# Hidden-activation transpose of the expert blocks moved from TensorE to 32×32 VectorE transposes, with a new row order for the down weights

A Trainium2 kernel in raw Bass, reviewed for correctness before it was run.

## The reference

~~~python
import math
import jax, jax.numpy as jnp
from jax import lax
import numpy as np
D_MODEL = 1024
BATCH = 1
SEQ = 512
DEPTH = 1
CHUNK = 64
Q_BLOCK = 128
D_PLE = 256
EPS = 1e-6
RET_HEADS = 4
RET_DK = 128
RET_DV = 128
RET_QK_WIDTH = RET_HEADS * RET_DK
RET_WIDTH = RET_HEADS * RET_DV
DIFF_HEADS = 4
DIFF_DH = 64
DIFF_DV = 2 * DIFF_DH
DIFF_QK_WIDTH = DIFF_HEADS * 2 * DIFF_DH
DIFF_WIDTH = DIFF_HEADS * DIFF_DV
MIX_WIDTH = RET_WIDTH + DIFF_WIDTH
IN_SPLITS = (RET_QK_WIDTH, RET_QK_WIDTH, RET_WIDTH, RET_WIDTH, DIFF_QK_WIDTH, DIFF_QK_WIDTH, DIFF_WIDTH)
IN_COLS = sum(IN_SPLITS)
N_GROUPS = 4
EXPERTS_PER_GROUP = 4
N_EXPERTS = N_GROUPS * EXPERTS_PER_GROUP
TOP_K_INNER = 2
D_EXPERT = 512
kernel_name = "hybrid_retention_diffattn_hmoe_ple"
def rmsnorm(x, g):
    xf = x.astype(jnp.float32)
    y = xf * lax.rsqrt(jnp.mean(xf * xf, axis=-1, keepdims=True) + EPS)
    return (y * g.astype(jnp.float32)).astype(x.dtype)
def retention(q, k, v, g):
    B, S, _ = q.shape
    nc = S // CHUNK
    dt = q.dtype
    f32 = jnp.float32
    def to_chunks(t, d):
        return t.astype(f32).reshape(B, nc, CHUNK, RET_HEADS, d).transpose(0, 1, 3, 2, 4)
    qc = to_chunks(q, RET_DK)
    kc = to_chunks(k, RET_DK) * (RET_DK ** -0.5)
    vc = to_chunks(v, RET_DV)
    log_g = jnp.log1p(-jnp.exp2(-5.0 - jnp.arange(RET_HEADS, dtype=f32)))
    pos = jnp.arange(CHUNK, dtype=f32)
    rel = pos[:, None] - pos[None, :]
    intra_decay = jnp.where(rel >= 0, jnp.exp(log_g[:, None, None] * jnp.maximum(rel, 0.0)), 0.0)
    q_decay = jnp.exp(log_g[:, None] * (pos + 1.0))
    k_decay = jnp.exp(log_g[:, None] * (CHUNK - 1.0 - pos))
    chunk_decay = jnp.exp(log_g * CHUNK)
    scores = jnp.einsum('bnhtd,bnhsd->bnhts', qc, kc) * intra_decay
    intra = jnp.einsum('bnhts,bnhse->bnhte', scores, vc)
    kv = jnp.einsum('bnhsd,bnhse->nbhde', kc * k_decay[:, :, None], vc)
    def step(state, kv_n):
        return chunk_decay[None, :, None, None] * state + kv_n, state
    _, prev = lax.scan(step, jnp.zeros((B, RET_HEADS, RET_DK, RET_DV), f32), kv)
    cross = jnp.einsum('bnhtd,nbhde->bnhte', qc * q_decay[:, :, None], prev)
    o = intra + cross
    o = o * lax.rsqrt(jnp.mean(o * o, axis=-1, keepdims=True) + EPS)
    o = o.transpose(0, 1, 3, 2, 4).reshape(B, S, RET_WIDTH)
    return (jax.nn.silu(g.astype(f32)) * o).astype(dt)
def diff_attention(q, k, v, lam, subln_g, lam_init):
    B, S, _ = q.shape
    nb = S // Q_BLOCK
    dt = q.dtype
    f32 = jnp.float32
    qh = q.astype(f32).reshape(B, S, DIFF_HEADS, 2, DIFF_DH) * (DIFF_DH ** -0.5)
    kh = k.astype(f32).reshape(B, S, DIFF_HEADS, 2, DIFF_DH)
    vh = v.astype(f32).reshape(B, S, DIFF_HEADS, DIFF_DV)
    qb = qh.reshape(B, nb, Q_BLOCK, DIFF_HEADS, 2, DIFF_DH).transpose(1, 0, 2, 3, 4, 5)
    slopes = jnp.exp2(-8.0 * jnp.arange(1, DIFF_HEADS + 1, dtype=f32) / DIFF_HEADS)
    key_pos = jnp.arange(S)
    def block(args):
        q_blk, start = args
        q_pos = start + jnp.arange(Q_BLOCK)
        s = jnp.einsum('bqhcd,bkhcd->bchqk', q_blk, kh)
        dist = jnp.abs(q_pos[:, None] - key_pos[None, :]).astype(f32)
        allowed = (key_pos[None, :] // CHUNK) <= (q_pos[:, None] // CHUNK)
        s = jnp.where(allowed, s - slopes[:, None, None] * dist, -jnp.inf)
        a = jax.nn.softmax(s, axis=-1)
        w = a[:, 0] - lam * a[:, 1]
        return jnp.einsum('bhqk,bkhe->bqhe', w, vh)
    o = lax.map(block, (qb, jnp.arange(nb) * Q_BLOCK))
    o = o.transpose(1, 0, 2, 3, 4).reshape(B, S, DIFF_HEADS, DIFF_DV)
    o = o * lax.rsqrt(jnp.mean(o * o, axis=-1, keepdims=True) + EPS) * subln_g.astype(f32)
    o = o * (1.0 - lam_init)
    return o.reshape(B, S, DIFF_WIDTH).astype(dt)
def hierarchical_moe(h, w_rg, b_rg, w_re, b_re, w_gate, w_up, w_down):
    B, S, D = h.shape
    f32 = jnp.float32
    t = h.reshape(B * S, D)
    lg = (t @ w_rg).astype(f32) + b_rg.astype(f32)
    g_idx = jnp.argmax(lg, axis=-1)
    g_w = jnp.take_along_axis(jax.nn.softmax(lg, axis=-1), g_idx[:, None], axis=-1)
    le = ((t @ w_re).astype(f32) + b_re.astype(f32)).reshape(-1, N_GROUPS, EXPERTS_PER_GROUP)
    le_sel = jnp.take_along_axis(le, g_idx[:, None, None], axis=1)[:, 0]
    top_v, top_i = lax.top_k(le_sel, TOP_K_INNER)
    top_w = jax.nn.softmax(top_v, axis=-1) * g_w
    w_in_group = jnp.sum(jax.nn.one_hot(top_i, EXPERTS_PER_GROUP, dtype=f32) * top_w[..., None], axis=1)
    combine = jax.nn.one_hot(g_idx, N_GROUPS, dtype=f32)[:, :, None] * w_in_group[:, None, :]
    combine = combine.reshape(-1, N_EXPERTS).astype(h.dtype)
    out = jnp.zeros_like(t)
    for gi in range(N_GROUPS):
        sl = slice(gi * EXPERTS_PER_GROUP, (gi + 1) * EXPERTS_PER_GROUP)
        hid = jax.nn.silu(jnp.einsum('td,edf->etf', t, w_gate[sl])) * jnp.einsum('td,edf->etf', t, w_up[sl])
        hid = hid * combine[:, sl].T[:, :, None]
        out = out + jnp.einsum('etf,efd->td', hid, w_down[sl])
    return out.reshape(B, S, D)
def setup_inputs(seed: int = 0) -> dict:
    key = jax.random.key(seed)
    ks = jax.random.split(key, 24)
    f32 = jnp.float32
    nrm = lambda k, shape, s: jax.random.normal(k, shape, f32) * s
    gain = lambda k, shape: 1.0 + 0.01 * jax.random.normal(k, shape, f32)
    return {
        "x": nrm(ks[0], (BATCH, SEQ, D_MODEL), 1.0),
        "p": nrm(ks[1], (DEPTH, BATCH, SEQ, D_PLE), 1.0),
        "norm_mix": gain(ks[2], (DEPTH, D_MODEL)),
        "w_in": nrm(ks[3], (DEPTH, D_MODEL, IN_COLS), D_MODEL ** -0.5),
        "lam_q1": nrm(ks[4], (DEPTH, DIFF_DH), 0.1),
        "lam_k1": nrm(ks[5], (DEPTH, DIFF_DH), 0.1),
        "lam_q2": nrm(ks[6], (DEPTH, DIFF_DH), 0.1),
        "lam_k2": nrm(ks[7], (DEPTH, DIFF_DH), 0.1),
        "diff_subln": gain(ks[8], (DEPTH, DIFF_DV)),
        "w_out": nrm(ks[9], (DEPTH, MIX_WIDTH, D_MODEL), MIX_WIDTH ** -0.5),
        "norm_ffn": gain(ks[10], (DEPTH, D_MODEL)),
        "w_router_group": nrm(ks[11], (DEPTH, D_MODEL, N_GROUPS), D_MODEL ** -0.5),
        "b_router_group": nrm(ks[12], (DEPTH, N_GROUPS), 0.01),
        "w_router_expert": nrm(ks[13], (DEPTH, D_MODEL, N_EXPERTS), D_MODEL ** -0.5),
        "b_router_expert": nrm(ks[14], (DEPTH, N_EXPERTS), 0.01),
        "w_gate": nrm(ks[15], (DEPTH, N_EXPERTS, D_MODEL, D_EXPERT), D_MODEL ** -0.5),
        "w_up": nrm(ks[16], (DEPTH, N_EXPERTS, D_MODEL, D_EXPERT), D_MODEL ** -0.5),
        "w_down": nrm(ks[17], (DEPTH, N_EXPERTS, D_EXPERT, D_MODEL), D_EXPERT ** -0.5),
        "norm_ple": gain(ks[18], (DEPTH, D_MODEL)),
        "w_ple_gate": nrm(ks[19], (DEPTH, D_MODEL, D_MODEL), D_MODEL ** -0.5),
        "w_ple_proj": nrm(ks[20], (DEPTH, D_PLE, D_MODEL), D_PLE ** -0.5),
        "norm_final": gain(ks[21], (D_MODEL,)),
    }
def reference(x, p, norm_mix, w_in, lam_q1, lam_k1, lam_q2, lam_k2, diff_subln, w_out,
              norm_ffn, w_router_group, b_router_group, w_router_expert, b_router_expert,
              w_gate, w_up, w_down, norm_ple, w_ple_gate, w_ple_proj, norm_final):
    f32 = jnp.float32
    for i in range(DEPTH):
        h = rmsnorm(x, norm_mix[i])
        proj = h @ w_in[i]
        rq, rk, rv, rg, dq, dk, dv = jnp.split(proj, np.cumsum(IN_SPLITS)[:-1].tolist(), axis=-1)
        lam_init = 0.8 - 0.6 * math.exp(-0.3 * i)
        lam = (jnp.exp(jnp.sum(lam_q1[i].astype(f32) * lam_k1[i].astype(f32)))
               - jnp.exp(jnp.sum(lam_q2[i].astype(f32) * lam_k2[i].astype(f32))) + lam_init)
        mix = jnp.concatenate([retention(rq, rk, rv, rg),
                               diff_attention(dq, dk, dv, lam, diff_subln[i], lam_init)], axis=-1)
        x = x + mix @ w_out[i]
        h = rmsnorm(x, norm_ffn[i])
        x = x + hierarchical_moe(h, w_router_group[i], b_router_group[i], w_router_expert[i],
                                 b_router_expert[i], w_gate[i], w_up[i], w_down[i])
        gate = jax.nn.sigmoid(rmsnorm(x, norm_ple[i]) @ w_ple_gate[i])
        x = x + gate * (p[i] @ w_ple_proj[i])
    return rmsnorm(x, norm_final)
_drawn_inputs = setup_inputs
def setup_inputs(seed=0):
    import zlib
    import numpy as np
    out = dict(_drawn_inputs(seed))
    spreads = {}
    factors = {'norm_mix': 3.078,
     'lam_k1': 3.126,
     'lam_q2': 3.169,
     'diff_subln': 8.0,
     'norm_ffn': 5.287,
     'b_router_group': 7.957,
     'b_router_expert': 5.427,
     'norm_ple': 8.0,
     'norm_final': 5.483}
    for name, (base, spread) in spreads.items():
        noise = np.random.default_rng([zlib.crc32(name.encode()), seed]).standard_normal(out[name].shape)
        drawn = base * np.exp(spread * noise) if base else spread * noise
        out[name] = __import__('jax').numpy.asarray(drawn.astype(out[name].dtype))
    for name, factor in factors.items():
        out[name] = (out[name] * factor).astype(out[name].dtype)
    return out
~~~

## The kernel before

This version passed the check below.

Parts that the change does not touch are left out, as marked.

~~~python
from contextlib import ExitStack
import numpy as np
import concourse.bass as bass
from concourse import mybir
F32 = mybir.dt.float32
F32R = mybir.dt.float32r
I32 = mybir.dt.int32
U32 = mybir.dt.uint32
ALU = mybir.AluOpType
ACT = mybir.ActivationFunctionType
X = mybir.AxisListType.X
P = 128
SEQ, D = 512, 1024
NT = SEQ // P
KD = D // P
CHUNK = 64
HEADS = 4
DK = 128
EPS = 1e-6
LAM_INIT = 0.2
D_PLE = 256
N_GROUPS, PER_GROUP, N_EXPERTS, D_EXPERT = 4, 4, 16, 512
TOP_K = 2
NR = N_GROUPS + N_EXPERTS
BLK = 64
GRP = 32
ROW_BUFS = 2
LOADS_0 = 8
LOADS_1 = 64
GROUP = 6
MAX_GROUPS = (TOP_K * SEQ - N_EXPERTS) // GRP + N_EXPERTS
MAX_BLOCKS = GROUP * (-(-(MAX_GROUPS // 2) // GROUP)) + 1
TABLE = MAX_BLOCKS + 3
SMALL = 2 * P + 4 + 64 + TABLE + 5 + P + 16 + 2 * TABLE
HALF = D // 2
N_PAIRS = TOP_K * SEQ
UC = 256
QKV = 512
PARTS = [3072, 2048, 2560, 0, 512, 1024, 1536]
DV, DQ, DKEY, RQ, RK, RV, RG = range(7)
IN_UNITS = 2 * len(PARTS)
OUT_UNITS = D // UC
UNITS = IN_UNITS + OUT_UNITS
NATURAL = (DV, RV, RG)
MASKED = -1e30
ROUND = 1.5 * 2.0 ** 23
ROUND_GRP = ROUND * GRP
ROUND_BLK = ROUND * BLK
RING = 3
PROJ_BANKS = 3
WARM_UP = 24
def unit_outs(u):
    return NT if u >= IN_UNITS or u // 2 in NATURAL else 2
def outs_before(u):
    return sum(unit_outs(v) for v in range(u))
def schedule():
    steps = []
    def outs(u, *js, split=True):
        steps.extend(("out", u, j) for j in js)
        if split and js[-1] == unit_outs(u) - 1:
            steps.append(("split", u + 2))
    for u in range(5):
# ... lines 63 to 108 left out
MIX_ROWS = [4, 5, 6, 7, 0, 1, 2, 3]
def over_blocks(engine, total, step, ahead=0, group=GROUP):
    with engine.Fori(0, (MAX_BLOCKS - 1) // group) as turn:
        def guarded(k):
            b = group * turn + (1 + k)
            with engine.If(b + ahead < total):
                step(b, k, turn)
                if k + 1 < group:
                    guarded(k + 1)
        guarded(0)
def shape_constants():
# ... lines 120 to 132 left out
    dst = np.broadcast_to(2 * (SEQ * k + P * i + tok - N_PAIRS), (P, TOP_K, NT))
    half = np.broadcast_to(s // BLK, (P, TABLE))
    small = np.concatenate([
        np.eye(P),
        (s < np.arange(P)[None, :]).astype(float),
        np.tile(np.arange(PER_GROUP), (P, 1)),
        np.tile(np.arange(2 * 32) * GRP, (P, 1)),
        np.tile(np.arange(TABLE) * BLK + ROUND_BLK, (P, 1)),
        np.tile(np.arange(RING, N_EXPERTS, RING), (P, 1)),
        np.tile(-(np.arange(P) % BLK), (P, 1)),
# ... lines 143 to 145 left out
    return decay.reshape(P, -1), bias.reshape(P, -1), small
def trunk(nc, x, p, norm_mix, w_in, lam_q1, lam_k1, lam_q2, lam_k2, diff_subln, w_out, norm_ffn,
          w_rg, b_rg, w_re, b_re, w_gate, w_up, w_down, norm_ple, w_ple_gate, w_ple_proj,
          norm_final, decay_tab, bias_tab, small_tab, out):
    ctx = ExitStack()
    with ctx:
        K = 1024
        base = -(-nc.sbuf_base // 32) * 32
        def at(name, kb, shape, dt=F32):
            return nc.alloc_sbuf_tensor_at(name, shape, dt, offset=base + int(kb * K))
        w_raw = [at(f"w_raw{i}", 8 * i, [P, KD, UC]) for i in range(2)]
        w_hi = [at(f"w_hi{i}", 16 + 8 * i, [P, KD, UC], F32R) for i in range(2)]
        w_lo = [at(f"w_lo{i}", 32 + 8 * i, [P, KD, UC], F32R) for i in range(2)]
        h2 = at("h2", 0, [P, NT, D])
        hT_hi = at("hT_hi", 48, [P, KD, SEQ], F32R)
        hT_lo = at("hT_lo", 108, [P, KD, SEQ], F32R)
        dkT = at("dkT", 64, [P, HEADS, SEQ])
        dv = at("dv", 72, [P, NT, QKV])
        mix_r = [at(f"mix_r{i}", 48 + 8 * i, [P, HEADS, SEQ], F32R) for i in range(2)]
        mix_d = [at(f"mix_d{i}", 64 + 8 * i, [P, HEADS, SEQ], F32R) for i in range(2)]
        ple = at("ple", 48, [P, NT, D])
        ple_proj = at("ple_proj", 32, [P, D_PLE // P, D])
        pT = at("pT", 72, [P, D_PLE // P, SEQ])
        p_sb = at("p_sb", 16, [P, NT, D_PLE])
        rows = [at(f"rows{i}", 64 + 2 * i, [P, D // 2]) for i in range(ROW_BUFS)]
        rowsT = at("rowsT", 68, [P, 4, 2, BLK])
        silu_g = at("silu_g", 70, [P, UC])
        hid = at("hid", 71, [P, UC])
        hidT = at("hidT", 72, [P, 2, 2, BLK])
        y_blk = [at(f"y_blk{i}", kb, [P, D // 2]) for i, kb in enumerate((73, 76, 101.25))]
        out_sb = at("out_sb", 76, [P, D])
        xr = at("xr", 80, [P, NT, D])
        small = at("small", 96, [P, SMALL])
        widths = [P, P, PER_GROUP, 2 * 32, TABLE, (N_EXPERTS - 1) // RING, P, 4 * NT, 2 * TABLE]
        starts = [sum(widths[:n]) for n in range(len(widths))]
        assert sum(widths) == SMALL
        (ident, tri, iota4, first_slots, blk_marks, iota_ring, minus_slot, pair_rows,
         row_offset) = [small[:, a:a + w] for a, w in zip(starts, widths)]
        subln_b = at("subln_b", 98.25, [P, P])
        ones = at("ones", 98.75, [P, P])
        gffn = at("gffn", 99.25, [P, D])
        w_r = at("w_r", 103.25, [P, KD, NR])
        cur = [104.0]
        def tiny(name, shape, dt=F32):
            n = int(np.prod(shape[1:])) * 4
            t = at(name, cur[0], shape, dt)
            cur[0] += -(-n // 32) * 32 / K
            assert cur[0] <= 107.75
            return t
        gffn_k = tiny("gffn_k", [P, KD])
        gple = tiny("gple", [P, KD])
        b_r = tiny("b_r", [P, NR])
        warm = tiny("warm", [P, 1])
        ssqh = tiny("ssqh", [P, 2 * HEADS, NT])
        rmsh = tiny("rmsh", [P, 2 * HEADS, NT])
        rstdh = tiny("rstdh", [P, 2 * HEADS, NT])
        eps = tiny("eps", [P, 1])
# ... lines 203 to 242 left out
        A = [at(f"A{i}", 180 + 4 * i, [P, 2, SEQ]) for i in range(2)]
        W = [at(f"W{i}", 188 + 0.5 * (i * (i + 1) // 2), [P, P * (i + 1)]) for i in range(NT)]
# ... lines 245 to 251 left out
        RING_AT = [107.75, 155.75, 0]
        ring_gu = [at(f"ring_gu{i}", RING_AT[i], [P, 2, KD, D_EXPERT]) for i in range(RING)]
        ring_dn = [at(f"ring_dn{i}", RING_AT[i] + 32, [P, D_EXPERT // P, D]) for i in range(RING)]
        x1T = [at(f"x1T{i}", 203.75 + i, [P, 2, P]) for i in range(2)]
        r0 = [76.0]
# ... lines 257 to 284 left out
        E = at("E", 42, [P, 2, NT, 4, 4])
# ... lines 286 to 288 left out
        nb_r = at("nb_r", 43.625, [P, 16])
        nb = at("nb", 43.75, [P, 1 + N_EXPERTS])
        one17 = at("one17", 43.875, [P, 1 + N_EXPERTS])
        cum = at("cum", 44, [P, 1 + N_EXPERTS])
        slots = at("slots", 44.25, [P, NT, 16])
        slot_e = at("slot_e", 44.5, [P, 2, NT, 16])
        slot_f = at("slot_f", 45, [P, 2, NT])
        blk_r = at("blk_r", 45.125, [P, 2 * NT])
        in_blk = at("in_blk", 45.25, [P, 2 * NT])
        blk_oh = at("blk_oh", 100.5, [P, 2 * NT, TABLE])
        blk_rows = at("blk_rows", 68, [P, 2, 2 * NT, TABLE])
        slot_oh = at("slot_oh", 203.75, [P, 2 * NT, P])
        grp_ge = at("grp_ge", 40, [1, 2 * MAX_BLOCKS, 16])
        grp_e = at("grp_e", 46, [1, 2 * MAX_BLOCKS])
        grp_rge = at("grp_rge", 43.25, [1, 2 * MAX_BLOCKS, 5])
        grp_q = at("grp_q", 46.25, [1, 2 * MAX_BLOCKS])
        code = [at(f"code{i}", 46.5 + 0.125 * i, [1, MAX_BLOCKS]) for i in range(2)]
        steps_f = at("steps_f", 45.75, [1, N_EXPERTS])
        steps_r = at("steps_r", 45.875, [1, N_EXPERTS])
        h2_rows = nc.dram_tensor("h2_rows", [2 * SEQ + 2, HALF], F32, kind="Internal").ap()
        y_rows = nc.dram_tensor("y_rows", [2 * N_PAIRS + 2, HALF], F32, kind="Internal").ap()
        bank = [ctx.enter_context(nc.psum_tensor(f"bank{i}", [P, 512], F32)) for i in range(8)]
        b_proj = [bank[0], bank[1], bank[7]]
        b_score = bank[2:6]
        b_o = bank[6]
        b_rank = bank[5]
        b_rows = [b_rank[:, P:P + TABLE], b_o[:, P:P + TABLE]]
        b_ple = [bank[0], bank[1], bank[7], bank[4]]
        b_gu, b_dn, b_xT, b_hT = bank[0], bank[1], bank[2], bank[3]
        b_gate = [bank[0:2], bank[6:8]]
        def sem(name):
            return ctx.enter_context(nc.semaphore(name))
        s_x = [sem(f"x_loaded{i}") for i in range(NT)]
        s_ident = sem("identity_loaded")
        s_gmix = sem("mix_gain_loaded")
        s_const = sem("constants_loaded")
        s_late = sem("late_constants_loaded")
        s_tab = sem("tables_loaded")
        s_lam = sem("lambda_vectors_loaded")
        s_raw = [sem(f"unit_loaded{i}") for i in range(2)]
        s_h2 = sem("h2_stored")
        s_gu = [[sem(f"gate_up_loaded{i}_{half}") for half in range(2)] for i in range(RING)]
        s_dn = [sem(f"down_loaded{i}") for i in range(RING)]
        s_pple = sem("ple_inputs_loaded")
        s_plegate = sem("ple_gate_loaded")
        s_rows = [sem(f"block_rows_loaded{i}") for i in range(ROW_BUFS)]
        s_ystored = sem("block_out_stored")
        s_gather = [sem(f"expert_rows_gathered{i}") for i in range(NT)]
        s_out = sem("out_stored")
        dve_chain = sem("dve_chain")
        act_chain = sem("act_chain")
        memsets = sem("memsets_done")
        column_ready = sem("table_column_ready")
        gathers_begun = sem("gathers_begun")
        scatters_begun = sem("scatters_begun")
        x_ssq = sem("x_rms_ready")
        xn_ready = sem("xn_ready")
# ... lines 346 to 375 left out
        x1_sq = sem("x1_squares_ready")
        sum2_ready = sem("x1_sum_ready")
        rms2_ready = sem("x1_rms_ready")
        h2_ready = sem("h2_ready")
        x1_T = sem("x1_transposed")
        x1T_ready = sem("x1T_ready")
        wr_ready = sem("router_weights_scaled")
        lg_done = sem("logits_done")
        gsub_ready = sem("group_logits_shifted")
        gexp_ready = sem("group_exp_ready")
        vd_ready = sem("expert_logit_gap_ready")
        ve_ready = sem("expert_exp_ready")
        member_ready = sem("members_ready")
        rank_done = sem("ranks_ready")
        slot_oh_ready = sem("slot_one_hots_ready")
        rows_done = sem("slot_rows_summed")
        rows_ready = sem("slot_rows_ready")
        table_ready = sem("block_tables_ready")
        p_T = sem("p_transposed")
        pT_ready = sem("pT_ready")
        ple_done = sem("ple_product_ready")
        ple_ready = sem("ple_evacuated")
        xT_done = sem("rows_transposed")
        xT_ready = sem("rowsT_ready")
        gu_half_done = sem("gate_up_first_half_done")
        gu_done = sem("gate_up_done")
        sg_ready = sem("silu_ready")
        hid_ready = sem("hidden_ready")
        hT_done = sem("hidden_transposed")
        hidT_ready = sem("hiddenT_ready")
        dn_done = sem("down_done")
        dn_bank_free = sem("down_bank_free")
        y_ready = sem("block_out_ready")
        pg_hi = sem("ple_gate_hi_ready")
        pg_lo = sem("ple_gate_lo_ready")
        x2_ready = sem("x2_ready")
        rms3_ready = sem("x2_rms_ready")
        x2_T = sem("x2_transposed")
        rstd3_ready = sem("x2_rstd_ready")
        x3_sq = sem("x3_squares_ready")
        sum4_ready = sem("x3_sum_ready")
        x2_hi = sem("x2_hi_ready")
        x2_lo = sem("x2_lo_ready")
        gate_done = sem("ple_gate_logits_ready")
        gate_ready = sem("ple_gate_ready")
        x3_ready = sem("x3_ready")
        rms4_ready = sem("x3_rms_ready")
        res_ready = sem("result_ready")
        def mix_of(part, q):
            return (mix_d if q < HEADS else mix_r)[part][:, q % HEADS, :]
        def o_of(n):
            return (dqT if n < HEADS else rqT)[:, n % HEADS, :].rearrange("p (t c) -> p t c", t=NT)
        P1_OUTS = outs_before(IN_UNITS)
        block = ctx.enter_context(nc.Block())
        @block.sync
        def _(sp):
            w_in_v = w_in.rearrange("(k p) n -> p k n", p=P)
# ... lines 433 to 453 left out
            load_x(3)
            load_unit(1)
            for n, v in enumerate((lam_q1, lam_k1, lam_q2, lam_k2)):
                sp.dma_start(lamv[:, n, :], v.rearrange("(o n) -> o n", o=1).to_broadcast([P, 64])).then_inc(s_lam, 16)
            sp.dma_start(subln_b[:], diff_subln.rearrange("(o n) -> o n", o=1).to_broadcast([P, P])).then_inc(s_late, 16)
            sp.dma_start(gple[:], norm_ple.rearrange("(k p) -> p k", p=P),
                         allow_slow_non_contiguous=True).then_inc(s_late, 16)
            sp.dma_start(gffn_k[:], norm_ffn.rearrange("(k p) -> p k", p=P),
                         allow_slow_non_contiguous=True).then_inc(s_late, 16)
            sp.dma_start(gffn[:], norm_ffn.rearrange("(o n) -> o n", o=1).to_broadcast([P, D])).then_inc(s_late, 16)
            sp.dma_start(w_r[:, :, 0:N_GROUPS], w_rg.rearrange("(k p) n -> p k n", p=P)).then_inc(s_late, 16)
            sp.dma_start(w_r[:, :, N_GROUPS:NR], w_re.rearrange("(k p) n -> p k n", p=P)).then_inc(s_late, 16)
            sp.dma_start(b_r[:, 0:N_GROUPS], b_rg.rearrange("(o n) -> o n", o=1).to_broadcast([P, N_GROUPS])).then_inc(s_late, 16)
            sp.dma_start(b_r[:, N_GROUPS:NR], b_re.rearrange("(o n) -> o n", o=1).to_broadcast([P, N_EXPERTS])).then_inc(s_late, 16)
            load_unit(2)
            load_unit(3)
            sp.dma_start(bias[:], bias_tab.rearrange("p (h t) -> p h t", h=HEADS)).then_inc(s_tab, 16)
            sp.dma_start(decay[:], decay_tab.rearrange("p (h t) -> p h t", h=HEADS)).then_inc(s_tab, 16)
            for u in range(4, UNITS):
                load_unit(u)
            sp.wait_ge(mix_lo, 2 * HEADS)
            sp.wait_ge(mix_hi, 2 * HEADS)
            def load_gu(e, slot, half):
                ks = slice(half * KD // 2, (half + 1) * KD // 2)
                for n, w in enumerate((w_gate, w_up)):
                    src = w[bass.ds(e, 1)].rearrange("o (q p j) f -> p (o q) j f", p=P, q=2)
                    sp.dma_start(ring_gu[slot][:, n, ks, :], src[:, half]).then_inc(s_gu[slot][half], 16)
            def load_dn(e, slot):
                sp.dma_start(ring_dn[slot][:].rearrange("p (q j) n -> p q j n", q=2),
                             w_down[bass.ds(e, 1)].rearrange("o (q p j) n -> p (o q) j n", p=P, q=2)).then_inc(s_dn[slot], 16)
            for e in range(2):
                load_gu(e, e, 0)
                load_gu(e, e, 1)
                load_dn(e, e)
            sp.wait_ge(x1_add, NT * (OUT_UNITS - 1))
            sp.dma_start(p_sb[:], p.rearrange("(t p) c -> p t c", p=P)).then_inc(s_pple, 16)
            sp.dma_start(ple_proj[:], w_ple_proj.rearrange("(k p) n -> p k n", p=P)).then_inc(s_pple, 16)
            sp.dma_start(h2_rows[2 * SEQ:2 * SEQ + 2].rearrange("r (a c) -> (r a) c", c=BLK),
                         small_tab[BLK:BLK + 2 * HALF // BLK, 0:BLK]).then_inc(s_h2, 16)
            for i in range(NT):
                sp.wait_ge(h2_ready, i + 1)
                sp.dma_start(h2_rows[2 * P * i:2 * P * (i + 1)].rearrange("(p q) c -> p (q c)", q=2),
                             h2[:, i, :]).then_inc(s_h2, 16)
            sp.wait_ge(s_h2, 16 * (NT + 1))
            sp.wait_ge(p_T, D_PLE // P)
            load_gu(2, 2, 0)
            load_gu(2, 2, 1)
            sp.wait_ge(table_ready, 1)
            sp.wait_ge(ple_ready, 2 * NT)
            for buf in range(ROW_BUFS):
                sp.wait_ge(s_rows[buf], 16)
            load_dn(2, 2)
            sp.dma_start(gfin[:], norm_final.rearrange("(o n) -> o n", o=1).to_broadcast([P, D])).then_inc(s_plegate, 16)
            def blocks_through(e):
                return sp.value_load(cum_i[0:1, bass.ds(e, 1)], min_val=1, max_val=MAX_BLOCKS)
            def reload_gu(e, slot):
                used = blocks_through(e - RING)
                sp.wait_ge(gu_half_done, used)
                load_gu(e, slot, 0)
                sp.wait_ge(gu_done, used)
                load_gu(e, slot, 1)
            def reload_dn(e, slot):
                sp.wait_ge(dn_done, blocks_through(e - RING))
                load_dn(e, slot)
            reload_gu(RING, 0)
            with sp.Fori(0, N_EXPERTS // RING - 1) as turn:
# ... lines 520 to 537 left out
        def _(pool):
# ... lines 539 to 545 left out
            def column(now, table, b):
                c = slice(b, b + 1) if isinstance(b, int) else bass.ds(b, 1)
                pool.tensor_copy(now[:], table[:, c]).then_inc(column_ready, 1)
                return bass.IndirectOffsetOnAxis(ap=now[:].bitcast(U32), axis=0)
            def gather(buf, rows_of):
                pool.sem_inc(gathers_begun, 1)
# ... lines 552 to 565 left out
            for b in range(ROW_BUFS):
                gather(b, bass.IndirectOffsetOnAxis(ap=src_row[:, b:b + 1].bitcast(U32), axis=0))
            pool.wait_ge(rows_ready, 2)
            total = pool.value_load(cum_i[0:1, N_EXPERTS - 1:N_EXPERTS], min_val=N_EXPERTS // 2, max_val=MAX_BLOCKS)
            pool.wait_ge(xT_done, 1)
            gather_by_column(ROW_BUFS, 0, ROW_BUFS, 1)
            def step(b, k, turn):
                pool.wait_ge(xT_done, b + 1)
                gather_by_column(b + ROW_BUFS, (1 + k) % ROW_BUFS, k % 3, 2 * b)
                scatter(b - 1, k % 2, 2 * b + 1)
            over_blocks(pool, total, step)
            scatter(total - 1, 2, 2 * total)
        @block.scalar
        def _(act):
# ... lines 580 to 715 left out
            act.wait_ge(table_ready, 1)
            total = act.value_load(cum_i[0:1, N_EXPERTS - 1:N_EXPERTS], min_val=N_EXPERTS // 2, max_val=MAX_BLOCKS)
            def rowsT_evac(b):
                act.wait_ge(xT_done, b + 1)
                nc.scalar.activation(rowsT[:], b_xT[:].rearrange("p (j q t) -> p j q t", j=4, q=2),
                                     ACT.Copy).then_inc(xT_ready, 1)
            def silu(b):
                act.wait_ge(gu_done, b + 1)
                nc.scalar.activation(silu_g[:], b_gu[:, 0:UC], ACT.Silu).then_inc(sg_ready, 1)
            rowsT_evac(0)
            link(nc.scalar.activation(warm[:], eps[:], ACT.Silu))
            silu(0)
            rowsT_evac(1)
            def step(b, k, turn):
                act.wait_ge(hid_ready, b)
                silu(b)
                rowsT_evac(b + 1)
            over_blocks(act, total, step)
            act.wait_ge(s_plegate, 32)
            act.wait_ge(dn_done, act.value_load(cum_i[0:1, N_EXPERTS - 2:N_EXPERTS - 1], min_val=1, max_val=MAX_BLOCKS))
# ... lines 736 to 768 left out
        def _(dve):
            chain = [0]
            V = nc.vector
# ... lines 772 to 775 left out
            def route():
# ... lines 777 to 815 left out
                dve.wait_ge(rank_done, 1)
                link(V.tensor_scalar(nb_r[:], b_rank[:, NT * 16:NT * 16 + 16], GRP / 2 - 0.5, ROUND_GRP, ALU.add, ALU.add))
                link(V.tensor_scalar(nb[:, 1:], nb_r[:], -ROUND_GRP, float(GRP), ALU.add, ALU.max))
                link(V.tensor_tensor_scan(cum[:], one17[:], nb[:], 0.0, ALU.mult, ALU.add))
                link(V.tensor_tensor(slots[:], b_rank[:, 0:NT * 16].rearrange("p (t e) -> p t e", t=NT),
# ... lines 821 to 829 left out
                def rows_in_blocks(w):
                    return V.tensor_tensor(blk_rows[:, w], blk_oh[:], wide(rows_of_pair[:, w], TABLE), ALU.mult)
                link(V.tensor_scalar(blk_r[:], pairs, 0.5 - BLK / 2, ROUND_BLK, ALU.add, ALU.add))
                V.scalar_tensor_tensor(in_blk[:], blk_r[:], -ROUND_BLK, pairs, ALU.add, ALU.subtract)
                link(V.tensor_tensor(blk_oh[:], wide(blk_r[:], TABLE), all_pairs(blk_marks), ALU.is_equal))
                rows_in_blocks(0)
                V.tensor_tensor(slot_oh[:], wide(in_blk[:], P), all_pairs(minus_slot), ALU.is_equal).then_inc(slot_oh_ready, 1)
                rows_in_blocks(1).then_inc(slot_oh_ready, 1)
                link(V.tensor_scalar(steps_f[:], cum[0:1, 1:], 0.5 / GRP, 0.25, ALU.mult, ALU.add))
                link(V.tensor_scalar(steps_r[:], steps_f[:], ROUND, None, ALU.add))
                V.tensor_scalar(cum_i[:, 0:N_EXPERTS], steps_r[:], -ROUND, None, ALU.add)
# ... lines 841 to 975 left out
                    softmax(n, *j) if n < HEADS else decayed(n - HEADS)
                elif step == "rms":
                    head_rstd(n)
                elif step == "norm":
                    head_norm(n)
                elif step == "mixT":
                    mix_split_lo(n)
            for u in range(OUT_UNITS):
                for i in range(NT):
                    m = NT * u + i
                    dve.wait_ge(proj_done, P1_OUTS + m + 1)
                    part = xr[:, i, u * UC:(u + 1) * UC]
                    V.tensor_tensor(part, b_proj[(P1_OUTS + m) % PROJ_BANKS][:, 0:UC], part, ALU.add).then_inc(x1_add, 1)
                    if u == OUT_UNITS - 1:
                        dve.wait_ge(x1_sq, m + 1)
                        V.tensor_reduce(sum2[:, i:i + 1], ssq2[:, i, :], X, ALU.add).then_inc(sum2_ready, 1)
                        dve.wait_ge(rms2_ready, i + 1)
                        link(V.reciprocal(rstd2[:, i:i + 1], rms2[:, i:i + 1]))
                        V.scalar_tensor_tensor(h2[:, i, :], xr[:, i, :], rstd2[:, i:i + 1], gffn[:], ALU.mult,
                                               ALU.mult).then_inc(h2_ready, 1)
                if u < 2:
                    split_lo(IN_UNITS + 2 + u)
            route()
            total = dve.value_load(cum_i[0:1, N_EXPERTS - 1:N_EXPERTS], min_val=N_EXPERTS // 2, max_val=MAX_BLOCKS)
            dve.sem_inc(y_ready, 1)
            def hidden(b):
                dve.wait_ge(sg_ready, b + 1)
                V.tensor_tensor(hid[:], silu_g[:], b_gu[:, UC:2 * UC], ALU.mult).then_inc(hid_ready, 1)
            def hiddenT(b):
                dve.wait_ge(hT_done, b + 1)
                V.tensor_copy(hidT[:], b_hT[:, 0:256].rearrange("p (j q t) -> p j q t", j=2, q=2)).then_inc(hidT_ready, 1)
            last_block = dve.value_load(cum_i[0:1, N_EXPERTS:], min_val=N_EXPERTS // 2 - 1, max_val=MAX_BLOCKS - 1)
            def evacuate_y(b, buf, fresh=False):
                dve.wait_ge(dn_done, b + 1)
                if not fresh:
                    dve.wait_ge(s_ystored, 16 * b)
                V.tensor_copy(y_blk[buf][:], b_dn[:]).then_inc(y_ready, 1)
            hidden(0)
            for b in range(2):
                hiddenT(b)
                hidden(b + 1)
                evacuate_y(b, b, fresh=True)
            def step(b, k, turn):
                hiddenT(b + 1)
                hidden(b + 2)
                evacuate_y(b + 1, k % 2)
            over_blocks(dve, total, step, ahead=2)
            def split_gate(pieces):
                for n in pieces:
                    q, k = n // KD, n % KD
                    dve.wait_ge(pg_hi, n + 1)
                    V.scalar_tensor_tensor(ple_lo[q][:, k, :], ple_gate_raw[:, k, q * HALF:(q + 1) * HALF],
                                           gple[:, k:k + 1], ple_hi[q][:, k, :].bitcast(F32), ALU.mult,
                                           ALU.subtract).then_inc(pg_lo, 1)
            hiddenT(last_block)
            evacuate_y(last_block, 2, fresh=True)
            split_gate(range(2 * KD))
            def stage6_a(i):
                dve.wait_ge(s_gather[i], 16 * TOP_K)
                link(V.scalar_tensor_tensor(xr[:, i, :], yg[i][0][:], w_top[0][:, i:i + 1], xr[:, i, :], ALU.mult, ALU.add))
                V.scalar_tensor_tensor(xr[:, i, :], yg[i][1][:], w_top[1][:, i:i + 1], xr[:, i, :], ALU.mult,
                                       ALU.add).then_inc(x2_ready, 1)
            def stage6_split(i):
                dve.wait_ge(x2_hi, i + 1)
                for q in range(2):
                    last = V.tensor_tensor(x2T_lo[i % 2][:, 4 * q:4 * q + 4, :],
                                           b_score[2 * (i % 2) + q][:].rearrange("p (k t) -> p k t", k=4),
                                           x2T_hi[i % 2][:, 4 * q:4 * q + 4, :].bitcast(F32), ALU.subtract)
                last.then_inc(x2_lo, 1)
                dve.wait_ge(rms3_ready, i + 1)
                V.reciprocal(rstd3[:, i:i + 1], rms3[:, i:i + 1]).then_inc(rstd3_ready, 1)
            def stage6_b(i):
                for q in range(2):
                    half = slice(q * HALF, (q + 1) * HALF)
                    dve.wait_ge(gate_ready, 2 * i + q + 1)
                    link(V.tensor_tensor(yg[i][0][:, half], yg[i][0][:, half], ple[:, i, half], ALU.mult))
                    V.tensor_tensor(xr[:, i, half], xr[:, i, half], yg[i][0][:, half], ALU.add).then_inc(x3_ready, 1)
                dve.wait_ge(x3_sq, 2 * i + 2)
                V.tensor_tensor(sum4[:, i:i + 1], ssq4[:, i, 0:1], ssq4[:, i, 1:2], ALU.add).then_inc(sum4_ready, 1)
                dve.wait_ge(rms4_ready, i + 1)
                link(V.reciprocal(rstd4[:, i:i + 1], rms4[:, i:i + 1]))
                if i:
                    dve.wait_ge(s_out, 32 * i)
# ... lines 1059 to 1062 left out
            for buf in range(ROW_BUFS):
                dve.wait_ge(s_rows[buf], 16 * ((total + (2 * ROW_BUFS - 1 - buf)) // ROW_BUFS))
            stage6_a(0)
            stage6_split(0)
# ... lines 1067 to 1074 left out
        def _(pe):
            T = nc.tensor
# ... lines 1077 to 1086 left out
            def xn_transpose(i):
# ... lines 1088 to 1090 left out
                for k in range(KD):
                    last = T.transpose(b_score[2 * (i % 2) + k // 4][:, (k % 4) * P:(k % 4 + 1) * P],
                                       xn[i % 2][:, k * P:(k + 1) * P], ident)
                last.then_inc(xn_T, 1)
            def unit_part(u, j):
# ... lines 1096 to 1124 left out
            def probs_transpose(h):
                pe.wait_ge(score_evac, NT * (h + 1))
                for i in range(NT):
                    pe.wait_ge(w_ready, NT * h + i + 1)
                    for j in range(i + 1):
                        last = T.transpose(b_score[j][:, i * P:(i + 1) * P], W[i][:, j * P:(j + 1) * P], ident)
                last.then_inc(wT_done, 1)
            def head_product(n):
# ... lines 1133 to 1157 left out
            def mix_transpose(q, n_ret):
# ... lines 1159 to 1162 left out
                for i in range(NT):
                    last = T.transpose(b_score[q % 4][:, i * P:(i + 1) * P], o_of(q)[:, i, :], ident)
                last.then_inc(mixT_done, 1)
            def out_part(m, chunks):
# ... lines 1167 to 1213 left out
            def x1_transpose(m):
# ... lines 1215 to 1218 left out
                for c in range(2):
                    k = 2 * u + c
                    last = T.transpose(b_score[m % 4][:, c * P:(c + 1) * P], xr[:, i, k * P:(k + 1) * P], ident)
                last.then_inc(x1_T, 1)
            def logits(m):
# ... lines 1224 to 1251 left out
            for c in range(D_PLE // P):
                for t in range(NT):
                    last = T.transpose(b_score[c][:, t * P:(t + 1) * P], p_sb[:, t, c * P:(c + 1) * P], ident)
                last.then_inc(p_T, 1)
            def ple_product(n):
# ... lines 1257 to 1282 left out
            pe.wait_ge(table_ready, 1)
            total = pe.value_load(cum_i[0:1, N_EXPERTS - 1:N_EXPERTS], min_val=N_EXPERTS // 2, max_val=MAX_BLOCKS)
            ANY = [(0, 0), (0, 1), (1, 1), (1, 2), (2, 2), (2, 0)]
            def step_code(b):
                code = pe.value_load(blk_code[0:1, bass.ds(b, 1)], min_val=LOADS_0 + LOADS_1, max_val=8 * LOADS_1 - 1)
                return code % LOADS_0, [code // LOADS_0 % (LOADS_1 // LOADS_0), code // LOADS_1]
            def in_slots(b, products, pairs):
# ... lines 1290 to 1297 left out
                    with pe.Else():
                        one_of(rest)
                one_of(pairs)
            def column_tiles(slots):
                if slots[0] == slots[1]:
                    return [(q, 0, BLK, slots[0]) for q in range(2)]
                return [(q, g * GRP, GRP, slots[g]) for g in range(2) for q in range(2)]
            def rows_transpose(buf, loads):
                pe.wait_ge(s_rows[buf], 16 * loads)
                for j in range(4):
                    last = T.transpose(b_xT[:, j * P:(j + 1) * P], rows[buf][:, j::4], ident)
                last.then_inc(xT_done, 1)
            def gate_up(b, pairs=ANY):
                def products(slots, loads):
                    pe.wait_ge(xT_ready, b + 1)
                    for k in range(KD):
                        if k % (KD // 2) == 0:
                            pe.wait_ge(s_gu[slots[0]][k // (KD // 2)], 32 * loads[0])
                            if slots[1] != slots[0]:
                                pe.wait_ge(s_gu[slots[1]][k // (KD // 2)], 32 * loads[1])
                        for q, t, n, s in column_tiles(slots):
                            last = T.matmul(b_gu[q * BLK + t:q * BLK + t + n, :], rowsT[:, k % 4, k // 4, t:t + n],
                                            ring_gu[s][:, :, k, q * UC:(q + 1) * UC],
                                            start=(k == 0), stop=(k == KD - 1))
                        if k == KD // 2 - 1:
                            last.then_inc(gu_half_done, 1)
                    last.then_inc(gu_done, 1)
                in_slots(b, products, pairs)
            def hidden_transpose(b):
                pe.wait_ge(hid_ready, b + 1)
                for j in range(2):
                    last = T.transpose(b_hT[:, j * P:(j + 1) * P], hid[:, j::2], ident)
                last.then_inc(hT_done, 1)
            def down(b, pairs=ANY):
                def products(slots, loads):
                    pe.wait_ge(hidT_ready, b + 1)
                    pe.wait_ge(y_ready, b + 1)
                    pe.wait_ge(s_dn[slots[0]], 16 * loads[0])
                    if slots[1] != slots[0]:
                        pe.wait_ge(s_dn[slots[1]], 16 * loads[1])
                    for kf in range(D_EXPERT // P):
                        for q, t, n, s in column_tiles(slots):
                            last = T.matmul(b_dn[q * BLK + t:q * BLK + t + n, :], hidT[:, kf % 2, kf // 2, t:t + n],
                                            ring_dn[s][:, kf, q * (D // 2):(q + 1) * (D // 2)],
                                            start=(kf == 0), stop=(kf == D_EXPERT // P - 1))
                    last.then_inc(dn_done, 1)
                in_slots(b, products, pairs)
            rows_transpose(0, 1)
            pe.wait_ge(ple_ready, 2 * NT)
            gate_up(0, pairs=[(0, 0), (0, 1)])
            rows_transpose(1, 1)
            def step(b, k, turn):
                hidden_transpose(b - 1)
                gate_up(b)
                with pe.If(turn % ROW_BUFS < 1):
                    rows_transpose(0, turn // ROW_BUFS + 2)
                with pe.Else():
                    rows_transpose(1, turn // ROW_BUFS + 2)
                down(b - 1)
            over_blocks(pe, total, step, group=1)
            hidden_transpose(total - 1)
            down(total - 1, pairs=[(0, 0), (2, 0)])
            def x2_transpose(i):
                pe.wait_ge(x2_ready, i + 1)
                if i >= 2:
                    pe.wait_ge(x2_lo, i - 1)
                for k in range(KD):
                    last = T.transpose(b_score[2 * (i % 2) + k // 4][:, (k % 4) * P:(k % 4 + 1) * P],
                                       xr[:, i, k * P:(k + 1) * P], ident)
                last.then_inc(x2_T, 1)
            x2_transpose(0)
            for i in range(NT):
                pe.wait_ge(x2_hi, i + 1)
                pe.wait_ge(x2_lo, i + 1)
                for q in range(2):
                    pe.wait_ge(pg_lo, KD * (q + 1))
                    if i >= 2:
                        pe.wait_ge(gate_ready, 2 * (i - 2) + q + 1)
                    three_pass(b_gate[i % 2][q][:], (x2T_hi[i % 2], x2T_lo[i % 2]), (ple_hi[q], ple_lo[q]), range(KD),
                               lambda w, k: w[:, k, :], lambda m, k: m[:, k, :]).then_inc(gate_done, 1)
                    if q == 0 and i + 1 < NT:
                        x2_transpose(i + 1)
_INS = ["x", "p", "norm_mix", "w_in", "lam_q1", "lam_k1", "lam_q2", "lam_k2", "diff_subln", "w_out", "norm_ffn",
        "w_router_group", "b_router_group", "w_router_expert", "b_router_expert", "w_gate", "w_up", "w_down",
        "norm_ple", "w_ple_gate", "w_ple_proj", "norm_final"]
_LEADING = {"x": 1, "p": 2, "norm_final": 0}
def kernel(**inputs):
    import concourse.bacc as bacc
    from concourse.bass_utils import run_bass_kernel_spmd
    nc = bacc.Bacc("TRN2", target_bir_lowering=False, num_devices=1)
    arrays, args = {}, []
    for name in _INS:
# ... lines 1390 to 1392 left out
        args.append(nc.dram_tensor(f"in_{name}", a.shape, mybir.dt.from_np(a.dtype), kind="ExternalInput").ap())
    for name, a in zip(("decay", "bias", "small"), shape_constants()):
        arrays[f"const_{name}"] = a
        args.append(nc.dram_tensor(f"const_{name}", a.shape, F32, kind="ExternalInput").ap())
    args.append(nc.dram_tensor("out", (SEQ, D), F32, kind="ExternalOutput").ap())
# ... lines 1398 to 1401 left out
~~~

## The change

The expert loop needs each block's hidden activations with features on partitions for the down product. This version drops the two TensorE transposes, their PSUM bank and the copy out of it. VectorE now turns `hid` straight into `hidT` in SBUF, 32×32 blocks at a time. The down weights are loaded as `(p j)`, four consecutive rows per partition, so that the block-wise transposes land on matching partitions. The VectorE order becomes hidden, evacuate, turn, which also protects `hidT` from being overwritten early.

~~~diff
--- before.py
+++ after.py
@@ -30,8 +30,9 @@
 GROUP = 6
 MAX_GROUPS = (TOP_K * SEQ - N_EXPERTS) // GRP + N_EXPERTS
 MAX_BLOCKS = GROUP * (-(-(MAX_GROUPS // 2) // GROUP)) + 1
 TABLE = MAX_BLOCKS + 3
+QUADS = P // GRP
 SMALL = 2 * P + 4 + 64 + TABLE + 5 + P + 16 + 2 * TABLE
 HALF = D // 2
 N_PAIRS = TOP_K * SEQ
 UC = 256
@@ -170,9 +171,9 @@
         rows = [at(f"rows{i}", 64 + 2 * i, [P, D // 2]) for i in range(ROW_BUFS)]
         rowsT = at("rowsT", 68, [P, 4, 2, BLK])
         silu_g = at("silu_g", 70, [P, UC])
         hid = at("hid", 71, [P, UC])
-        hidT = at("hidT", 72, [P, 2, 2, BLK])
+        hidT = at("hidT", 72, [P, D_EXPERT // P, BLK])
         y_blk = [at(f"y_blk{i}", kb, [P, D // 2]) for i, kb in enumerate((73, 76, 101.25))]
         out_sb = at("out_sb", 76, [P, D])
         xr = at("xr", 80, [P, NT, D])
         small = at("small", 96, [P, SMALL])
@@ -313,9 +314,9 @@
         b_o = bank[6]
         b_rank = bank[5]
         b_rows = [b_rank[:, P:P + TABLE], b_o[:, P:P + TABLE]]
         b_ple = [bank[0], bank[1], bank[7], bank[4]]
-        b_gu, b_dn, b_xT, b_hT = bank[0], bank[1], bank[2], bank[3]
+        b_gu, b_dn, b_xT = bank[0], bank[1], bank[2]
         b_gate = [bank[0:2], bank[6:8]]
         def sem(name):
             return ctx.enter_context(nc.semaphore(name))
         s_x = [sem(f"x_loaded{i}") for i in range(NT)]
@@ -400,9 +401,8 @@
         gu_half_done = sem("gate_up_first_half_done")
         gu_done = sem("gate_up_done")
         sg_ready = sem("silu_ready")
         hid_ready = sem("hidden_ready")
-        hT_done = sem("hidden_transposed")
         hidT_ready = sem("hiddenT_ready")
         dn_done = sem("down_done")
         dn_bank_free = sem("down_bank_free")
         y_ready = sem("block_out_ready")
@@ -478,10 +478,10 @@
                 for n, w in enumerate((w_gate, w_up)):
                     src = w[bass.ds(e, 1)].rearrange("o (q p j) f -> p (o q) j f", p=P, q=2)
                     sp.dma_start(ring_gu[slot][:, n, ks, :], src[:, half]).then_inc(s_gu[slot][half], 16)
             def load_dn(e, slot):
-                sp.dma_start(ring_dn[slot][:].rearrange("p (q j) n -> p q j n", q=2),
-                             w_down[bass.ds(e, 1)].rearrange("o (q p j) n -> p (o q) j n", p=P, q=2)).then_inc(s_dn[slot], 16)
+                sp.dma_start(ring_dn[slot][:],
+                             w_down[bass.ds(e, 1)].rearrange("o (p j) n -> p (o j) n", p=P)).then_inc(s_dn[slot], 16)
             for e in range(2):
                 load_gu(e, e, 0)
                 load_gu(e, e, 1)
                 load_dn(e, e)
@@ -1000,35 +1000,40 @@
             dve.sem_inc(y_ready, 1)
             def hidden(b):
                 dve.wait_ge(sg_ready, b + 1)
                 V.tensor_tensor(hid[:], silu_g[:], b_gu[:, UC:2 * UC], ALU.mult).then_inc(hid_ready, 1)
-            def hiddenT(b):
-                dve.wait_ge(hT_done, b + 1)
-                V.tensor_copy(hidT[:], b_hT[:, 0:256].rearrange("p (j q t) -> p j q t", j=2, q=2)).then_inc(hidT_ready, 1)
+            def hidden_turned(b):
+                dve.wait_ge(hid_ready, b + 1)
+                for c in range(QUADS):
+                    q, g = divmod(c, 2)
+                    for h in range(2):
+                        last = V.transpose(hidT[(2 * q + h) * GRP:(2 * q + h + 1) * GRP, :, g * GRP:(g + 1) * GRP],
+                                           hid[c * GRP:(c + 1) * GRP, h * P:(h + 1) * P].rearrange("p (d m) -> p m d", m=4))
+                last.then_inc(hidT_ready, 1)
             last_block = dve.value_load(cum_i[0:1, N_EXPERTS:], min_val=N_EXPERTS // 2 - 1, max_val=MAX_BLOCKS - 1)
             def evacuate_y(b, buf, fresh=False):
                 dve.wait_ge(dn_done, b + 1)
                 if not fresh:
                     dve.wait_ge(s_ystored, 16 * b)
                 V.tensor_copy(y_blk[buf][:], b_dn[:]).then_inc(y_ready, 1)
             hidden(0)
+            hidden_turned(0)
             for b in range(2):
-                hiddenT(b)
                 hidden(b + 1)
                 evacuate_y(b, b, fresh=True)
+                hidden_turned(b + 1)
             def step(b, k, turn):
-                hiddenT(b + 1)
                 hidden(b + 2)
                 evacuate_y(b + 1, k % 2)
+                hidden_turned(b + 2)
             over_blocks(dve, total, step, ahead=2)
             def split_gate(pieces):
                 for n in pieces:
                     q, k = n // KD, n % KD
                     dve.wait_ge(pg_hi, n + 1)
                     V.scalar_tensor_tensor(ple_lo[q][:, k, :], ple_gate_raw[:, k, q * HALF:(q + 1) * HALF],
                                            gple[:, k:k + 1], ple_hi[q][:, k, :].bitcast(F32), ALU.mult,
                                            ALU.subtract).then_inc(pg_lo, 1)
-            hiddenT(last_block)
             evacuate_y(last_block, 2, fresh=True)
             split_gate(range(2 * KD))
             def stage6_a(i):
                 dve.wait_ge(s_gather[i], 16 * TOP_K)
@@ -1322,13 +1327,8 @@
                         if k == KD // 2 - 1:
                             last.then_inc(gu_half_done, 1)
                     last.then_inc(gu_done, 1)
                 in_slots(b, products, pairs)
-            def hidden_transpose(b):
-                pe.wait_ge(hid_ready, b + 1)
-                for j in range(2):
-                    last = T.transpose(b_hT[:, j * P:(j + 1) * P], hid[:, j::2], ident)
-                last.then_inc(hT_done, 1)
             def down(b, pairs=ANY):
                 def products(slots, loads):
                     pe.wait_ge(hidT_ready, b + 1)
                     pe.wait_ge(y_ready, b + 1)
@@ -1336,9 +1336,9 @@
                     if slots[1] != slots[0]:
                         pe.wait_ge(s_dn[slots[1]], 16 * loads[1])
                     for kf in range(D_EXPERT // P):
                         for q, t, n, s in column_tiles(slots):
-                            last = T.matmul(b_dn[q * BLK + t:q * BLK + t + n, :], hidT[:, kf % 2, kf // 2, t:t + n],
+                            last = T.matmul(b_dn[q * BLK + t:q * BLK + t + n, :], hidT[:, kf, t:t + n],
                                             ring_dn[s][:, kf, q * (D // 2):(q + 1) * (D // 2)],
                                             start=(kf == 0), stop=(kf == D_EXPERT // P - 1))
                     last.then_inc(dn_done, 1)
                 in_slots(b, products, pairs)
@@ -1346,17 +1346,16 @@
             pe.wait_ge(ple_ready, 2 * NT)
             gate_up(0, pairs=[(0, 0), (0, 1)])
             rows_transpose(1, 1)
             def step(b, k, turn):
-                hidden_transpose(b - 1)
+                pe.wait_ge(hid_ready, b)
                 gate_up(b)
                 with pe.If(turn % ROW_BUFS < 1):
                     rows_transpose(0, turn // ROW_BUFS + 2)
                 with pe.Else():
                     rows_transpose(1, turn // ROW_BUFS + 2)
                 down(b - 1)
             over_blocks(pe, total, step, group=1)
-            hidden_transpose(total - 1)
             down(total - 1, pairs=[(0, 0), (2, 0)])
             def x2_transpose(i):
                 pe.wait_ge(x2_ready, i + 1)
                 if i >= 2:
~~~

## The check

The check is the build for the chip, then a run in the instruction-level simulator with its race detector on. The run must end, and the outputs must be finite and agree with the reference within bounds. The ways it can end:

A. it passes
B. a data race: two accesses to the same memory (SBUF, PSUM or DRAM) that nothing orders, a PSUM bank conflict among them
C. a semaphore race: a wait that different increments can meet, or an increment or clear that is not ordered with a wait and can change what the wait sees
D. deadlock or hang: instructions wait on each other for ever, whether the build finds the cycle, the simulator stops, or the run times out
E. NaN or inf turns up in an output or on the way
F. wrong values: finite, but they differ from the reference by more than the check allows
G. a read of memory that was never written or still holds another tile's data, or an access out of bounds
H. the build refuses the kernel: no space, an operand or instruction that the hardware rules do not allow, or a check of the builder such as low-precision accumulation
I. the chip stops the program with an error

## The review, before the run

**Layout.** `hid[q*64+t, f]` holds feature F = 256q + f.
- `load_dn` now puts row F = 4p + j at `ring_dn[p, j]`, so `hidT[p, kf, t]` must hold feature 4p + kf.
- With f = 128h + 4d + m, p = 64q + 32h + d and kf = m.
- The output slice `(2*q + h) * GRP` gives partitions 64q + 32h + d.
- The input view `"p (d m) -> p m d"` delivers four 32-wide runs, one per m. With c = 2q + g, input partition 32c + t' is token 32g + t', which matches output columns `g * GRP`.
- Example: q=1, g=0, h=1, d=5, m=2 is F = 256+128+20+2 = 406 = 4·101+2, and 64+32+5 = 101. Correct.
- All 128 partitions, 4 kf values and 64 tokens are covered by the 8 instructions.
- The Trainium skill (VectorE page) says the engine transposes independent 32×32 blocks, which is what this needs.

**`hidT`: VectorE writes, TensorE reads.**
- Read after write: `pe.wait_ge(hidT_ready, b + 1)`, with one increment per block on the last transpose.
- Write after read: `hidden_turned(b+1)` follows `evacuate_y(b)`, which waits `dn_done >= b+1`, so `down(b)` has finished reading.
- `pT` shares 72–73 KB. `ple_product` precedes `gate_up(0)` on TensorE, and `hidden(0)` waits through `sg_ready` and `gu_done`, so the first write is ordered.

**`hid`: now written and read by VectorE only.**
- Read after write is closed by `dve.wait_ge(hid_ready, b + 1)`. The skill's VectorE page warns that the pipeline drain alone does not make this safe.
- Write after read is the weaker side. `hidden(b+1)` overwrites `hid` after `hidden_turned(b)`, and its `sg_ready` wait does not imply that those transposes completed. Only in-order issue on one engine orders them. A later stream's writes follow the earlier stream's reads, so this should be accepted.

**`b_gu`.** The removed TensorE transpose carried the guard for its reuse. `pe.wait_ge(hid_ready, b)` replaces it before `gate_up(b)`, so `hidden(b-1)` has read bank 0. `silu(b-1)` finished earlier still. Bank 3 is idle in the loop, and `x2_transpose(0)` comes after `x2_ready`.

**Counts.**
- VectorE turns block 0, then 1 and 2 in the static loop. In `step(b)` with `ahead=2` it turns b+2 = 3..total−1. That is `total` increments of `hidT_ready`, and the last `down(total - 1)` needs `total`.
- `y_ready` starts at 1 and reaches `total` after `evacuate_y(total-2)`, which precedes the last `down`. `evacuate_y(last_block, ...)` then waits `dn_done >= total`.

**Deadlock.**
- `hidden(1)` needs `gate_up(1)`, which needs `hid_ready >= 1`, given by `hidden(0)`.
- `evacuate_y(0)` needs `down(0)`, which needs `hidden_turned(0)`, already issued.
- In steady state `evacuate_y(b+1)` needs `down(b+1)`, whose `hidT` was turned in the previous step.
- Its `s_ystored` wait needs Pool's `scatter(b-1)`, gated on `xT_done >= b+1`, which TensorE reaches before `gate_up(b)`. No cycle.

**Build.**
- `hidT` keeps its 1 KB.
- Each transpose has one fp32 SBUF input and starts at 0, 32, 64 or 96 on both sides.
- The three-dimensional strided input and output of `V.transpose` are new here.
- `"o (p j) n -> p (o j) n"` merges a unit dimension whose stride does not match j. The old `(o q)` merge happened to have compatible strides. It is legal if size-1 dimensions are ignored, as they normally are.
- The destination is contiguous, and `s_dn` still gets 16 per load.

**Numerics.** The same 512 products are summed in another order, in fp32.

**Least trust.** The same-engine overwrite of `hid` comes first, then the builder's handling of `V.transpose` on these views and the `(o j)` merge.

A 66%, B 12%, C 1%, D 3%, E 1%, F 5%, G 1%, H 10%, I 1%

Forecast: A

## The result

The version failed with a data race.

~~~text
RaceCondition: Single-core race (core 0)
WRITE(hid_72) without proper synchronization with prior op READ(hid_72) which is DVE instruction #334, but this WRITE is only synchronized with DVE instructions through #333.
Prior Instruction I-2084 : DVE StreamTranspose wait:S[hidden_ready]>=1 out=[dt.float32@hidT_73_set:[[256, 32], [64, 4], [1, 32]]] in=[dt.float32@hid_72_set:[[256, 32], [1, 4], [4, 32]]] 
Current Instruction I-2093 : DVE TensorTensor wait:S[silu_ready]>=2 out=[dt.float32@hid_72_set:[[256, 128], [1, 256]]] in=[dt.float32@silu_g_71_set:[[256, 128], [1, 256]], dt.float32@bank0_set+256:[[512, 128], [1, 256]]] op=AluOpType.mult  update:S[hidden_ready]++1
~~~

## The repair

A later version passed the same check. Against the failing version:

~~~diff
--- before.py
+++ after.py
@@ -994,18 +994,20 @@
                         V.scalar_tensor_tensor(h2[:, i, :], xr[:, i, :], rstd2[:, i:i + 1], gffn[:], ALU.mult,
                                                ALU.mult).then_inc(h2_ready, 1)
                 if u < 2:
                     split_lo(IN_UNITS + 2 + u)
             route()
             total = dve.value_load(cum_i[0:1, N_EXPERTS - 1:N_EXPERTS], min_val=N_EXPERTS // 2, max_val=MAX_BLOCKS)
             dve.sem_inc(y_ready, 1)
             def hidden(b):
                 dve.wait_ge(sg_ready, b + 1)
+                if not isinstance(b, int) or b:
+                    dve.wait_ge(hidT_ready, b)
                 V.tensor_tensor(hid[:], silu_g[:], b_gu[:, UC:2 * UC], ALU.mult).then_inc(hid_ready, 1)
             def hidden_turned(b):
                 dve.wait_ge(hid_ready, b + 1)
                 for c in range(QUADS):
                     q, g = divmod(c, 2)
                     for h in range(2):
                         last = V.transpose(hidT[(2 * q + h) * GRP:(2 * q + h + 1) * GRP, :, g * GRP:(g + 1) * GRP],
                                            hid[c * GRP:(c + 1) * GRP, h * P:(h + 1) * P].rearrange("p (d m) -> p m d", m=4))
                 last.then_inc(hidT_ready, 1)
~~~

## Why

**The fault.** Nothing the checker counts orders the VectorE transposes that read `hid` before the next VectorE multiply that overwrites it.

In the version before, TensorE read `hid` in `hidden_transpose` and signalled `hT_done`. VectorE waited for it with `dve.wait_ge(hT_done, b + 1)` in `hiddenT(b)`, which stood before `hidden(b + 1)`. That wait served the copy out of the PSUM bank. It also guaranteed that the old contents of `hid` had been read.

The change moves the reads to VectorE and deletes `hT_done`. The transposes now signal only `hidT_ready`, through `last.then_inc(hidT_ready, 1)`. Its only waiter is TensorE, in `down`.

**How the message comes about.**
- The current instruction waits for `silu_ready` to reach 2 and writes `hid`, so it is the multiply of `hidden(1)`.
- The prior instruction waits for `hidden_ready` to reach 1 and reads `hid` with no offset over 32 partitions. It is the transpose with c = 0 and h = 0 in `hidden_turned(0)`, the first of eight.
- In code order the sequence is `hidden(0)`, `hidden_turned(0)`, `hidden(1)`.
- A `silu_ready` of 2 means that `silu(1)` is done. That implies two increments of `gu_done` and, through `act.wait_ge(hid_ready, b)` and `pe.wait_ge(hid_ready, b)` with b = 1, one of `hid_ready`.
- The chain therefore reaches back to the multiply of `hidden(0)` and stops there. The new wait in `hidden_turned`, `dve.wait_ge(hid_ready, b + 1)`, gives VectorE the same knowledge and no more.

This fits "only synchronized with DVE instructions through #333", with #334 the first transpose. By this reasoning all eight transposes are uncovered; the message names only the first.

The other indirect route closes too late. `down(0)` waits for `hidT_ready`, and `evacuate_y(0)` waits for `dn_done`, but `evacuate_y(0)` stands after `hidden(1)`. The same order recurs in `step`, where `hidden(b + 2)` precedes `evacuate_y(b + 1, k % 2)`.

**The repair.** The line that removes the fault is `dve.wait_ge(hidT_ready, b)` in `hidden(b)`, before the multiply. `hidT_ready` rises once per block, on the eighth transpose. A value of b therefore says that blocks 0 to b−1 have been turned, and block b−1 is the last one read from `hid`.

The counts agree on every trip. `hidden(1)` needs 1, given by `hidden_turned(0)`, and `hidden(2)` needs 2. The first trip of `step` has b = 1, so `hidden(3)` needs 3 after turns 0, 1 and 2. Every increment comes from earlier instructions on the same engine whose own waits do not depend on this multiply, so the wait adds no cycle.

The guard `if not isinstance(b, int) or b` only drops the empty wait for block 0 and emits it whenever `b` is a run-time value. It cures nothing by itself.

The wait is a real ordering on completion, not a way round the check. The repair touches nothing else, so the transpose views, the `(p j)` order of `w_down`, the `hidT` layout, the `b_gu` guard and the remaining counts passed unchanged.

**Not settled.** The failing run is shown only by its race report, so it is open whether the values would have been right without the wait. The checker's general rule for one engine overwriting what it has just read is seen here only in this one case.

## On a chip

Probably no harm. In the model of held instructions on the Trainium skill's page "VectorE: DVE Perf Modes", a Vector instruction whose SBUF input starts in another quadrant than the last one read waits until all earlier Vector instructions finish. The last transpose starts at partition 96 and the multiply at partition 0, so the multiply would be held, but no run on a chip is shown.

## The review in hindsight

The review found the exact place and put it first under least trust, yet dismissed it. It wrote: "Only in-order issue on one engine orders them. A later stream's writes follow the earlier stream's reads, so this should be accepted." As to semaphores the first sentence is correct, and so is the remark that the `sg_ready` wait "does not imply that those transposes completed".

The step that went wrong is "so this should be accepted". It takes issue order as enough for the overwrite and assumes that the race detector does too. No line of the passing version with an unguarded same-engine overwrite was cited in support.

The code gave reason for doubt. The same change adds `dve.wait_ge(hid_ready, b + 1)` for the opposite hazard between the VectorE multiply and the transposes, so issue order was not being relied on there. The deleted `dve.wait_ge(hT_done, b + 1)` had stood between the reading of `hid` and its next overwrite. The review checked that a new wait stands in for the guard that `b_gu` lost with `hidden_transpose`, but accepted `hid` without one.

Following `sg_ready >= 2` back through `gu_done` and `hid_ready` ends at the multiply of `hidden(0)`, one instruction short of the first transpose. With no wait covering the reads, as the review itself had found, B deserved far more than 12%.

## What to carry to other kernels

When a read of a buffer moves to the engine that also rewrites the buffer, check overwrite-after-read again: the race detector here did not accept issue order on VectorE as completion of an earlier read. For each deleted semaphore, list every buffer its wait protected, not only the one it was named for, and find the new wait for each. Follow the wait before the overwrite back to the last instruction it proves complete; if that instruction comes before the reader, add a wait on an increment made by the last reader.
